# Final boundary: the last residual half-row of the second token tile is seeded in PSUM, accumulated in place by TensorE, and normalised straight from PSUM

A Trainium2 kernel in raw Bass, reviewed for correctness before it was run.

## The reference

~~~python
import jax, jax.numpy as jnp
from jax import lax
import numpy as np
D_MODEL = 1024
BATCH = 1
SEQ = 256
DEPTH = 2
N_A_LAYERS = DEPTH // 2
N_B_LAYERS = DEPTH - N_A_LAYERS
CONV_WIDTH = 3
D_FF = ((8 * D_MODEL // 3 + 127) // 128) * 128
HEAD_DIM = 128
N_HEADS = D_MODEL // HEAD_DIM
BLOCK_SIZE = 256
TOP_K_BLOCKS = 3
Q_CHUNK = 128
EPS = 1e-6
kernel_name = "yoco_shortconv_moba_convffn"
def rmsnorm(x, g):
    xf = x.astype(jnp.float32)
    y = xf * lax.rsqrt(jnp.mean(xf * xf, axis=-1, keepdims=True) + EPS)
    return (y * g.astype(jnp.float32)).astype(x.dtype)
def causal_dwconv(x, w):
    c = x.shape[-1]
    return lax.conv_general_dilated(
        x, w[:, None, :].astype(x.dtype), window_strides=(1,),
        padding=[(CONV_WIDTH - 1, 0)], dimension_numbers=("NWC", "WIO", "NWC"),
        feature_group_count=c)
def short_conv_mixer(h, w_in, w_conv, w_out):
    bg, cg, xv = jnp.split(h @ w_in, 3, axis=-1)
    return (bg * causal_dwconv(cg * xv, w_conv)) @ w_out
def conv_ffn(h, w_up, w_conv, b_conv, w_down):
    g, u = jnp.split(h @ w_up, 2, axis=-1)
    g = causal_dwconv(g, w_conv) + b_conv.astype(h.dtype)
    return (jax.nn.silu(g) * u) @ w_down
def alibi_slopes(n_heads):
    return jnp.asarray([2.0 ** (-8.0 * (i + 1) / n_heads) for i in range(n_heads)], dtype=jnp.float32)
def shared_kv(x, kv_norm, w_kv):
    b, s, _ = x.shape
    h = rmsnorm(x, kv_norm)
    k, v = jnp.split(h @ w_kv, 2, axis=-1)
    n_blocks = -(-s // BLOCK_SIZE)
    pad = n_blocks * BLOCK_SIZE - s
    def to_blocks(t):
        t = t.reshape(b, s, N_HEADS, HEAD_DIM).transpose(0, 2, 1, 3)
        t = jnp.pad(t, ((0, 0), (0, 0), (0, pad), (0, 0)))
        return t.reshape(b, N_HEADS, n_blocks, BLOCK_SIZE, HEAD_DIM)
    k_blocks, v_blocks = to_blocks(k), to_blocks(v)
    k_mean = jnp.mean(k_blocks.astype(jnp.float32), axis=3)
    return k_blocks, v_blocks, k_mean
def moba_attention(q, k_blocks, v_blocks, k_mean):
    b, h, s, dh = q.shape
    n_blocks = k_blocks.shape[2]
    n_chunks = s // Q_CHUNK
    k_eff = min(TOP_K_BLOCKS, n_blocks)
    scale = dh ** -0.5
    slopes = alibi_slopes(h)[None, :, None, None]
    bi = jnp.arange(b)[:, None, None, None]
    hi = jnp.arange(h)[None, :, None, None]
    offs = jnp.arange(BLOCK_SIZE, dtype=jnp.int32)
    kbs = k_eff * BLOCK_SIZE
    def chunk(c):
        start = c * Q_CHUNK
        q_c = lax.dynamic_slice_in_dim(q, start, Q_CHUNK, axis=2)
        pos_q = start + jnp.arange(Q_CHUNK, dtype=jnp.int32)
        own = start // BLOCK_SIZE
        gate = jnp.einsum("bhqd,bhnd->bhqn", q_c.astype(jnp.float32), k_mean)
        gate = jnp.where(jnp.arange(n_blocks) < own, gate, -jnp.inf)
        _, idx = lax.top_k(gate, k_eff)
        sel_valid = idx < own
        k_sel = k_blocks[bi, hi, idx]
        v_sel = v_blocks[bi, hi, idx]
        s_sel = jnp.einsum("bhqd,bhqjsd->bhqjs", q_c, k_sel).astype(jnp.float32) * scale
        dist_sel = (pos_q[None, None, :, None, None] - (idx[..., None] * BLOCK_SIZE + offs)).astype(jnp.float32)
        s_sel = jnp.where(sel_valid[..., None], s_sel - slopes[..., None] * dist_sel, -jnp.inf)
        k_own = lax.dynamic_index_in_dim(k_blocks, own, axis=2, keepdims=False)
        v_own = lax.dynamic_index_in_dim(v_blocks, own, axis=2, keepdims=False)
        s_own = jnp.einsum("bhqd,bhsd->bhqs", q_c, k_own).astype(jnp.float32) * scale
        dist_own = pos_q[:, None] - (own * BLOCK_SIZE + offs)[None, :]
        s_own = jnp.where(dist_own >= 0, s_own - slopes * dist_own.astype(jnp.float32), -jnp.inf)
        logits = jnp.concatenate([s_sel.reshape(b, h, Q_CHUNK, kbs), s_own], axis=-1)
        p = jax.nn.softmax(logits, axis=-1)
        p_sel = p[..., :kbs].reshape(b, h, Q_CHUNK, k_eff, BLOCK_SIZE).astype(q.dtype)
        p_own = p[..., kbs:].astype(q.dtype)
        return (jnp.einsum("bhqjs,bhqjsd->bhqd", p_sel, v_sel)
                + jnp.einsum("bhqs,bhsd->bhqd", p_own, v_own))
    outs = lax.map(chunk, jnp.arange(n_chunks, dtype=jnp.int32))
    return outs.transpose(1, 2, 0, 3, 4).reshape(b, h, s, dh)
def setup_inputs(seed: int = 0) -> dict:
    key = jax.random.key(seed)
    ks = jax.random.split(key, 16)
    D, F = D_MODEL, D_FF
    def nrm(k, shape, fan_in):
        return jax.random.normal(k, shape, jnp.float32) * (fan_in ** -0.5)
    def gain(k, shape):
        return 1.0 + 0.05 * jax.random.normal(k, shape, jnp.float32)
    return {
        "x": jax.random.normal(ks[0], (BATCH, SEQ, D), jnp.float32),
        "norm_mix": gain(ks[1], (DEPTH, D)),
        "norm_ffn": gain(ks[2], (DEPTH, D)),
        "ffn_w_up": nrm(ks[3], (DEPTH, D, 2 * F), D),
        "ffn_conv": nrm(ks[4], (DEPTH, CONV_WIDTH, F), CONV_WIDTH),
        "ffn_conv_b": 0.01 * jax.random.normal(ks[5], (DEPTH, F), jnp.float32),
        "ffn_w_down": nrm(ks[6], (DEPTH, F, D), F),
        "a_w_in": nrm(ks[7], (N_A_LAYERS, D, 3 * D), D),
        "a_conv": nrm(ks[8], (N_A_LAYERS, CONV_WIDTH, D), CONV_WIDTH),
        "a_w_out": nrm(ks[9], (N_A_LAYERS, D, D), D),
        "kv_norm": gain(ks[10], (D,)),
        "w_kv": nrm(ks[11], (D, 2 * D), D),
        "b_w_q": nrm(ks[12], (N_B_LAYERS, D, D), D),
        "b_w_o": nrm(ks[13], (N_B_LAYERS, D, D), D),
        "final_norm": gain(ks[14], (D,)),
    }
def reference(x, norm_mix, norm_ffn, ffn_w_up, ffn_conv, ffn_conv_b, ffn_w_down,
              a_w_in, a_conv, a_w_out, kv_norm, w_kv, b_w_q, b_w_o, final_norm):
    b, s, d = x.shape
    k_blocks = v_blocks = k_mean = None
    for i in range(DEPTH):
        h = rmsnorm(x, norm_mix[i])
        if i < N_A_LAYERS:
            x = x + short_conv_mixer(h, a_w_in[i], a_conv[i], a_w_out[i])
        else:
            j = i - N_A_LAYERS
            q = (h @ b_w_q[j]).reshape(b, s, N_HEADS, HEAD_DIM).transpose(0, 2, 1, 3)
            o = moba_attention(q, k_blocks, v_blocks, k_mean)
            x = x + o.transpose(0, 2, 1, 3).reshape(b, s, d) @ b_w_o[j]
        x = x + conv_ffn(rmsnorm(x, norm_ffn[i]), ffn_w_up[i], ffn_conv[i], ffn_conv_b[i], ffn_w_down[i])
        if i == N_A_LAYERS - 1:
            k_blocks, v_blocks, k_mean = shared_kv(x, kv_norm, w_kv)
    return rmsnorm(x, final_norm)
_drawn_inputs = setup_inputs
def setup_inputs(seed=0):
    import zlib
    import numpy as np
    out = dict(_drawn_inputs(seed))
    spreads = {}
    factors = {'ffn_conv_b': 8.0, 'kv_norm': 3.929}
    for name, (base, spread) in spreads.items():
        noise = np.random.default_rng([zlib.crc32(name.encode()), seed]).standard_normal(out[name].shape)
        drawn = base * np.exp(spread * noise) if base else spread * noise
        out[name] = __import__('jax').numpy.asarray(drawn.astype(out[name].dtype))
    for name, factor in factors.items():
        out[name] = (out[name] * factor).astype(out[name].dtype)
    return out
~~~

## The kernel before

This version passed the check below.

Parts that the change does not touch are left out, as marked.

~~~python
from contextlib import ExitStack
import concourse.bass as bass
from concourse import mybir
F32 = mybir.dt.float32
F32R = mybir.dt.float32r
ALU = mybir.AluOpType
ACT = mybir.ActivationFunctionType
AX_X = mybir.AxisListType.X
P = 128
EPS = 1e-6
RAW = 6
SPLIT = 3
MASKED = -1e30
def build(nc, x, norm_mix, norm_ffn, ffn_w_up, ffn_conv, ffn_conv_b, ffn_w_down,
          a_w_in, a_conv, a_w_out, kv_norm, w_kv, b_w_q, b_w_o, final_norm, out):
    _, S, D = x.shape
    F = ffn_conv.shape[2]
    KD = D // P
    NH = D // P
    TAPS = ffn_conv.shape[1]
    UNITS = F // (2 * P)
    FT = F // P
    COLS = KD * 256
    SCALE = float(P) ** -0.5
    SLOPE = [2.0 ** (-8.0 * (h + 1) / NH) for h in range(NH)]
    assert S == 2 * P and D == 1024 and UNITS * 2 * P == F and COLS == 2 * D and UNITS % 4 == 3
    A_IN, A_B, A_OUT = 0, KD, KD + KD // 2
    FFN = [A_OUT + KD // 2, 0]
# ... lines 29 to 32 left out
    SLOTS = FFN[1] + 3 * UNITS
    LOOPED = 4
    TURN = 3 * LOOPED
    TURNS = (UNITS - 3) // LOOPED
    assert TURN % RAW == 0 and TURN % SPLIT == 0
    AHEAD = [FFN[0] + 1, V0 + 1, FFN[1] + 1]
    SPARE = SPLIT
# ... lines 40 to 74 left out
    with ExitStack() as ctx:
        def sb(name, shape, dt=F32):
            return ctx.enter_context(nc.sbuf_tensor(name, shape, dt))
        def sem(name):
            return ctx.enter_context(nc.semaphore(name))
# ... lines 80 to 84 left out
        mix_lo = sb("mix_lo", [P, KD, S], F32R)
        v_hi = sb("v_hi", [P, 2, D], F32R)
        v_lo = sb("v_lo", [P, 2, D], F32R)
        kq_hi = sb("kq_hi", [P, 2, 2, 512], F32R)
        kq_lo = sb("kq_lo", [P, 2, 2, 512], F32R)
        pt_hi = sb("pt_hi", [P, 2, 384], F32R)
        pt_lo = sb("pt_lo", [P, 2, 384], F32R)
        scratch = sb("scratch", [P, 2 * D])
        gain = sb("gain", [P, D])
        dist = sb("dist", [P, 384])
        ident = sb("ident", [P, P])
        par_rows = sb("par_rows", [P, 3, P])
        a_par = sb("a_par", [P, (TAPS + 1) * KD])
        g_par = sb("g_par", [P, KD])
        inv_ms = sb("inv_ms", [P, 2])
        f_par = sb("f_par", [P, 2, (TAPS + 1) * FT + KD])
        sumsq = sb("sumsq", [P, 2, 2])
        msq = sb("msq", [P, 2, 2])
        tail_sq = sb("tail_sq", [P, 1])
        tail_ms = sb("tail_ms", [P, 1])
        rstd = sb("rstd", [P, 2])
        minus_half = sb("minus_half", [P, 1])
        mx = sb("mx", [P, 2, 2])
        nbias = sb("nbias", [P, 2, 2])
        psums = sb("psums", [P, 2, 2])
        rinv = sb("rinv", [P, 2, 2])
        hB = wgt[:, :, SPARE, :].rearrange("p a (k n) -> p a k n", k=KD)
        normed = scratch[:].rearrange("p (t n) -> p t n", t=2)
        inv_all = dist[:, 0:S]
        x_scaled = scratch[:].rearrange("p (h t k n) -> p h t k n", h=2, t=2, k=4)
        conv_out = scratch[:].rearrange("p (f n) -> p f n", f=KD)
        glu = scratch[:, 0:1024].rearrange("p (b e n) -> p b e n", b=2, e=2)
        logits = scratch[:, 0:768].rearrange("p (e n) -> p e n", e=2)
        opening = scratch[:, 1024:2048].rearrange("p (t n) -> p t n", t=2)
        whole = scratch[:, 1024:2048].rearrange("p (b e n) -> p b e n", b=2, e=2)
        a_whole = gain[:].rearrange("p (b e n) -> p b e n", b=2, e=2)
        act_hi = kq_hi[:].rearrange("p a b n -> p (a b n)").rearrange("p (u e n) -> p u e n", u=4, e=2)
        act_lo = kq_lo[:].rearrange("p a b n -> p (a b n)").rearrange("p (u e n) -> p u e n", u=4, e=2)
        pair = [ctx.enter_context(nc.psum_tensor(f"pair{i}", [P, 2, 512], F32)) for i in range(2)]
        acc = [[ctx.enter_context(nc.psum_tensor(f"acc{t}{h}", [P, 512], F32)) for h in range(2)] for t in range(2)]
# ... lines 125 to 213 left out
        STAT = [0, 1, 2, 2, 3, 4]
        GAIN = [norm_mix[0], norm_ffn[0], kv_norm, norm_mix[1], norm_ffn[1], final_norm]
        HID = [hA, hA, hA, hB, hA]
        LAST = [A_OUT + KD // 2 - 1, FFN[0] + 3 * UNITS - 1, O0 + KD // 2 - 1, FFN[1] + 3 * UNITS - 1]
        GAINED = [1, 4, 5]
        def turned(n, t, h):
            return step4(n if n < 3 else n - 1, t, h)
        def by_feature(t, h):
            return normed[:, t, 512 * h:512 * h + 512].rearrange("p (k n) -> p k n", k=4)
        def step4(n, t, h):
            return 4 * n + 2 * t + h + 1
        def start_step(t, h):
            return 2 * h + t + 1
        BY_HALF = [(t, h) for h in range(2) for t in range(2)]
        def a_turn(i, b):
            return 2 * i + b + 1
        def f_turn(l, j, b):
            return 2 * (l * (UNITS - 1) + j - 1) + b + 1
        def head_bank(h):
            return pair[0][:, h % 2, :] if h >= NH - 2 else acc[h // 2 % 2][h % 2][:]
        block = ctx.enter_context(nc.Block())
        @block.sync
        def _(sp):
            def load(s, src, turn=None):
                if s >= RAW:
                    sp.wait_ge(w_lo_ready, after(s - RAW + 1, turn, TURN))
                if s == RAW:
                    sp.wait_ge(early_lo, 1)
                sp.dma_start(raw[:, s % RAW, :].rearrange("p (k n) -> p k n", k=src.shape[1]), src).then_inc(landed[s % RAW], 16)
            def wide(w, c0):
                return w[:, :, bass.ds(c0, 256)]
            def ffn_loads(l, j, turn=None):
                s, at = gate_slot(l, j), after(j, turn, LOOPED)
                load(s, wide(up_rows[l], at * 256), turn)
                load(s + 1, wide(up_rows[l], at * 256 + F), turn)
                if j >= 2:
                    load(s + 2, down_rows[l][:, bass.ds(at * 2 - 4, 2), :], turn)
            def ffn_stream(l):
                for j in range(3):
# ... lines 253 to 259 left out
            def x_block(t, h):
                sp.dma_start(xs[:, t, 512 * h:512 * h + 512], x_rows[:, t, 512 * h:512 * h + 512]).then_inc(x_in[t][h], 16)
            def first_quarter(q):
                part = raw[:, 0, :].rearrange("p (q k n) -> p q k n", q=4, n=256)[:, q]
                sp.dma_start(part, in_rows[:, 2 * q:2 * q + 2, D:D + 256]).then_inc(first_landed[q] if q < 3 else landed[0], 16)
            x_block(0, 0)
            x_block(1, 0)
# ... lines 267 to 273 left out
            for g, landing in enumerate((second_landed, landed[1])):
                sp.dma_start(halves[:, g], in_rows[:, 4 * g:4 * g + 4, 2 * D:2 * D + 256]).then_inc(landing, 16)
                if g == 0:
                    sp.dma_start(par_rows[KD:(TAPS + 1) * KD, 0, :],
# ... lines 278 to 290 left out
                load(A_IN + 2 * i + 1, wide(in_rows, 2 * D + 256 * i))
            for i in range(KD // 2):
                load(A_B + i, wide(in_rows, 256 * i))
            for i in range(KD // 2):
                load(A_OUT + i, aout_rows[:, 2 * i:2 * i + 2, :])
            ffn_stream(0)
            for i in range(KD // 2):
                load(V0 + i, wide(kv_rows, D + 256 * (0, 1, 3, 2)[i]))
            for i in range(KD // 2):
                load(KQ0 + 2 * i, wide(kv_rows, 256 * i))
                load(KQ0 + 2 * i + 1, wide(q_rows, 256 * i))
            for i in range(KD // 2):
                load(O0 + i, o_rows[:, 2 * i:2 * i + 2, :])
            ffn_stream(1)
            for h in range(2):
                sp.wait_ge(normed_ready, step4(5, 0, h))
                sp.dma_start(out_rows[:, 0, 512 * h:512 * h + 512],
                             normed[:, 0, 512 * h:512 * h + 512]).then_inc(stored, 16)
            for h, cols in enumerate((slice(0, 512), slice(768, 1024))):
                sp.wait_ge(tail_scaled, h + 1)
                sp.dma_start(out_rows[:, 1, cols], normed[:, 1, cols]).then_inc(stored, 16)
            sp.wait_ge(stored, 80)
        @block.gpsimd
        def _(pool):
            def root(z, t):
                pool.wait_ge(ms_full, 2 * z + t + 1)
                pool.tensor_tensor(rstd[:, t:t + 1], msq[:, t, 1:2], minus_half[:], ALU.pow).then_inc(rstd_ready, 1)
            pool.memset(ident[:], 0.0).then_inc(zeroed, 1)
            pool.memset(minus_half[:], -0.5).then_inc(zeroed, 1)
            pool.wait_ge(zeroed, 2)
            pool.affine_select(out=ident[:], in_=ident[:], compare_op=ALU.not_equal, fill=1.0, base=0,
                               pattern=[[-1, P]], channel_multiplier=1).then_inc(consts, 1)
            pool.wait_ge(first_hi, 1)
            early = [w[:, 0:COLS // 4] for w in split_slot(0)]
            pool.tensor_tensor(early[1], raw[:, 0, 0:COLS // 4], early[0].bitcast(F32), ALU.subtract).then_inc(early_lo, 1)
            for t in range(2):
                root(0, t)
            pool.wait_ge(inv_all_ready, 1)
            for i in range(KD // 2):
                pool.wait_ge(a_sum, a_turn(i, 0))
                c = a_whole[:, 0]
                pool.tensor_tensor(c, c, inv_all.unsqueeze(1).to_broadcast([P, 2, S]), ALU.mult).then_inc(c_scaled, 1)
            pool.wait_ge(c_scaled, KD // 2)
            pool.iota(dist[:, 0:128], pattern=[[1, 128]], base=0, channel_multiplier=-1,
                      allow_small_or_imprecise_dtypes=True).then_inc(zeroed, 1)
            pool.iota(dist[:, 128:384], pattern=[[1, 256]], base=-P, channel_multiplier=-1,
                      allow_small_or_imprecise_dtypes=True).then_inc(zeroed, 1)
            pool.wait_ge(zeroed, 4)
            pool.affine_select(out=dist[:, 0:128], in_=dist[:, 0:128], compare_op=ALU.is_ge, fill=MASKED, base=0,
# ... lines 340 to 346 left out
        def _(act):
            def hi(s, turn=None):
                act.wait_ge(landed[s % RAW], after(16 * (s // RAW + 1), turn, 16 * (TURN // RAW)))
                if s >= SPLIT:
                    act.wait_ge(slot_done, after(before(s) + 1, turn, TURN))
                act.activation(split_slot(s)[0], raw[:, s % RAW, :], ACT.Copy).then_inc(w_hi_ready, 2 if s + 1 in AHEAD else 1)
            def hi_ahead(o):
                s = AHEAD[o]
                act.wait_ge(landed[s % RAW], 16 * (s // RAW + 1))
                if o == 2:
                    act.wait_ge(slot_done, O0)
                act.activation(split_slot(s)[0], raw[:, s % RAW, :], ACT.Copy).then_inc(ahead_hi, 1)
            def square(z, t, h):
                part = xs[:, t, 512 * h:512 * h + 512]
                if z:
                    act.wait_ge(x_new, step4(z - 1, t, h))
                    spare = acc[t][h][:]
                else:
# ... lines 365 to 367 left out
                    spare = gain[:, 0:512]
                act.activation(spare, part, ACT.Square, accum_out=sumsq[:, t, h:h + 1]).then_inc(squared, 1)
            def start_hi(t, h):
                act.wait_ge(normed_ready, start_step(t, h))
                act.activation(hA[:, 0, 4 * h:4 * h + 4, P * t:P * t + P], x_scaled[:, h, t],
                               ACT.Copy).then_inc(h_hi_ready, 1)
            def h_hi(n, t, h):
                if n == 2:
                    act.wait_ge(kv_scaled, 2 * t + h + 1)
                elif n == 3:
                    act.wait_ge(normed_ready, step4(3, t, h))
                else:
                    act.wait_ge(x_T, turned(n, t, h))
                part = by_feature(t, h) if n in (2, 3) else tr[h].rearrange("p (k n) -> p k n", k=4)
                act.activation(HID[n][:, 0, 4 * h:4 * h + 4, P * t:P * t + P], part, ACT.Copy).then_inc(h_hi_ready, 1)
            def load_gain(n):
                if n > 1:
                    act.wait_ge(normed_ready, step4(GAINED[GAINED.index(n) - 1], 1, 1))
                else:
                    act.wait_ge(gated, KD // 2)
                act.dma_start(gain[:], GAIN[n].rearrange("(a n) -> a n", a=1).to_broadcast([P, D])).then_inc(gain_in, 16)
            def boundary(r, n):
                for h in range(2):
# ... lines 391 to 519 left out
            def mixer_cross(i, b):
# ... lines 521 to 526 left out
                else:
                    act.wait_ge(slot_done, A_B + 2 * (i - KD // 2) + b + 1)
                    k = 2 * (i - KD // 2) + b
                    act.wait_ge(*((gated, k - 1) if k >= 2 else (a_conv_done, KD) if k else (cx_ready, KD // 2)))
                act.activation(a_whole[:, b], cross[b], ACT.Copy).then_inc(a_cross, 1)
            mixer_cross(0, 0)
            hi(2)
            act.wait_ge(inv_T, 1)
            act.activation(inv_all, acc[0][0][:, 0:S], ACT.Copy).then_inc(inv_all_ready, 1)
            hi(3)
            mixer_cross(0, 1)
# ... lines 538 to 543 left out
            def mixed(i):
                act.wait_ge(gated, i + 1)
                act.activation(mix_hi[:, 2 * i:2 * i + 2, :], conv_out[:, 2 * i:2 * i + 2, :],
                               ACT.Copy).then_inc(mix_hi_ready, 1)
            for k in range(KD // 2):
                mixer_cross(KD // 2 + k // 2, k % 2)
# ... lines 550 to 578 left out
            def heads_probs(p):
                for e in range(2):
                    act.wait_ge(probs_T, 2 * p + e + 1)
                    act.activation(pt_hi[:, e, :], head_bank(2 * p + e)[:, 0:384], ACT.Copy).then_inc(pt_hi_ready, 1)
            def heads_mixed(p):
                for e in range(2):
                    act.wait_ge(heads_out, 2 * p + e + 1)
                    act.activation(mix_hi[:, 2 * p + e, :], head_bank(2 * p + e)[:, 0:256], ACT.Copy).then_inc(mix_hi_ready, 1)
            for p in range(NH // 2 - 1):
                kq_copy(2 * p + 2)
# ... lines 589 to 600 left out
            exp(NH - 1)
            hi_ahead(2)
            heads_probs(NH // 2 - 1)
            hi(O0 + 3)
            heads_mixed(NH // 2 - 1)
            hi(FFN[1])
            boundary(2, 4)
            ffn(1)
            def last_boundary():
                def scale_first(h):
                    cols = slice(512 * h, 512 * h + 512)
                    act.wait_ge(gained, step4(GAINED.index(5), 0, h))
                    act.activation(normed[:, 0, cols], normed[:, 0, cols], ACT.Copy, scale=rstd[:, 0:1]).then_inc(normed_ready, 1)
                for h in range(2):
                    square(4, 0, h)
                act.wait_ge(rstd_ready, 9)
                scale_first(0)
                square(4, 1, 0)
                act.wait_ge(tail_x, 2)
                act.activation(acc[1][1][:, 0:256], xs[:, 1, 512:768], ACT.Square,
                               accum_out=tail_sq[:]).then_inc(tail_squared, 1)
                scale_first(1)
                act.wait_ge(rstd_ready, 10)
                act.wait_ge(gained, step4(GAINED.index(5), 1, 1))
                act.activation(normed[:, 1, 512:768], normed[:, 1, 512:768], ACT.Copy,
                               scale=rstd[:, 1:2]).then_inc(tail_normed, 1)
                act.wait_ge(tail_normed, 1)
                act.dma_start(out_rows[:, 1, 512:768], normed[:, 1, 512:768]).then_inc(stored, 16)
            last_boundary()
        @block.vector
        def _(dve):
            def lo(s, turn=None):
                dve.wait_ge(w_hi_ready, after(s + 1, turn, TURN))
                whi, wlo = split_slot(s)
                dve.tensor_tensor(wlo, raw[:, s % RAW, :], whi.bitcast(F32),
                                  ALU.subtract).then_inc(w_lo_ready, 2 if s + 1 in AHEAD else 1)
            def lo_half(s, g):
                dve.wait_ge(w_hi_ready, s + 1)
                whi, wlo = [w[:, g * COLS // 2:(g + 1) * COLS // 2] for w in split_slot(s)]
                ins = dve.tensor_tensor(wlo, raw[:, s % RAW, g * COLS // 2:(g + 1) * COLS // 2], whi.bitcast(F32), ALU.subtract)
                if g:
                    ins.then_inc(w_lo_ready, 1)
            def lo_ahead(o):
                dve.wait_ge(ahead_hi, o + 1)
                whi, wlo = split_slot(AHEAD[o])
                dve.tensor_tensor(wlo, raw[:, AHEAD[o] % RAW, :], whi.bitcast(F32), ALU.subtract).then_inc(ahead_lo, 1)
            def residual(r, t, h):
                dve.wait_ge(*((slot_done, LAST[r] + 1) if t and h else (acc_done, 3 * r + 2 * t + h + 1)))
                part = xs[:, t, 512 * h:512 * h + 512]
                if r:
                    dve.tensor_tensor(part, part, acc[t][h][:], ALU.add).then_inc(x_new, 1)
                else:
                    dve.wait_ge(rstd_ready, t + 1)
                    dve.scalar_tensor_tensor(out=part, in0=acc[t][h][:], scalar=rstd[:, t:t + 1], in1=part,
                                             op0=ALU.mult, op1=ALU.add).then_inc(x_new, 1)
            def mean_square(z, t):
                dve.wait_ge(squared, step4(z, t, 0) if z else start_step(t, 0))
                dve.tensor_scalar(msq[:, t, 0:1], sumsq[:, t, 0:1], 1.0 / D, EPS, ALU.mult, ALU.add).then_inc(ms_part, 1)
                dve.wait_ge(squared, step4(z, t, 1) if z else start_step(t, 1))
                dve.wait_ge(ms_part, 2 * z + t + 1)
                dve.tensor_scalar(msq[:, t, 1:2], sumsq[:, t, 1:2], 1.0 / D, msq[:, t, 0:1],
                                  ALU.mult, ALU.add).then_inc(ms_full, 1)
            def apply_gain(n, t, h):
                dve.wait_ge(gain_in, 16 * (GAINED.index(n) + 1))
                dve.wait_ge(x_new, step4(STAT[n] - 1, t, h))
                cols = slice(512 * h, 512 * h + 512)
                dve.tensor_tensor(normed[:, t, cols], xs[:, t, cols], gain[:, cols], ALU.mult).then_inc(gained, 1)
            def normalise(n, t):
                dve.wait_ge(rstd_ready, 2 * STAT[n] + t + 1)
                for h in range(2):
                    cols = slice(512 * h, 512 * h + 512)
                    if n == 2:
                        dve.wait_ge(x_new, step4(1, t, h))
                        dve.tensor_scalar(normed[:, t, cols], xs[:, t, cols], rstd[:, t:t + 1], None,
                                          ALU.mult).then_inc(normed_ready, 1)
                    else:
                        dve.wait_ge(gained, step4(GAINED.index(n), t, h))
                        dve.tensor_scalar(normed[:, t, cols], normed[:, t, cols], rstd[:, t:t + 1], None,
                                          ALU.mult).then_inc(normed_ready, 1)
            def feature_scale(n, t):
                for h in range(2):
                    dve.wait_ge(x_T, step4(2, t, h))
                    if n == 3:
                        dve.wait_ge(h_lo_ready, step4(2, t, h))
                    at = (TAPS + 1) * FT + 4 * h
                    weights = f_par[:, n - 2, at:at + 4].unsqueeze(2).to_broadcast([P, 4, P])
                    dve.tensor_tensor(by_feature(t, h), acc[t][h][:].rearrange("p (k n) -> p k n", k=4), weights,
                                      ALU.mult).then_inc(kv_scaled if n == 2 else normed_ready, 1)
            def h_lo(n, t):
                for h in range(2):
                    dve.wait_ge(h_hi_ready, step4(n, t, h))
                    dve.tensor_tensor(HID[n][:, 1, 4 * h:4 * h + 4, P * t:P * t + P],
                                      by_feature(t, h) if n in (2, 3) else tr[h].rearrange("p (k n) -> p k n", k=4),
                                      HID[n][:, 0, 4 * h:4 * h + 4, P * t:P * t + P].bitcast(F32),
                                      ALU.subtract).then_inc(h_lo_ready, 1)
            def shared_boundary():
# ... lines 697 to 705 left out
                dve.wait_ge(rstd_ready, 6)
                dve.tensor_scalar(normed[:, 1, 0:512], xs[:, 1, 0:512], rstd[:, 1:2], None, ALU.mult).then_inc(normed_ready, 2)
                lo_half(V0 + 2, 0)
                feature_scale(2, 1)
# ... lines 710 to 876 left out
            dve.wait_ge(ms_full, 2)
            dve.reciprocal(inv_ms[:], msq[:, :, 1]).then_inc(inv_ready, 1)
            second_half_lo(1)
            a_whole_sum(0, 0)
            lo(2)
            dve.wait_ge(par_T, 1)
            dve.tensor_copy(a_par[:], acc[0][1][:, 0:(TAPS + 1) * KD]).then_inc(par_ready, 1)
            for l in range(2):
                dve.tensor_copy(f_par[:, l, :], acc[1][l][:, 0:(TAPS + 1) * FT + KD]).then_inc(par_ready, 1)
            dve.wait_ge(par_ready, 3)
            lo(3)
# ... lines 888 to 950 left out
                heads_probs(p)
                lo(KQ0 + 2 * p + 5)
                if p < NH // 2 - 2:
                    lo(KQ0 + 2 * p + 6)
            heads_mixed(NH // 2 - 2)
            row_max(NH - 2)
            row_max(NH - 1)
            normal_probs(NH - 2)
            normal_probs(NH - 1)
            lo(O0 + 2)
            heads_probs(NH // 2 - 1)
            lo(O0 + 3)
            heads_mixed(NH // 2 - 1)
            lo_ahead(2)
            lo(FFN[1])
            boundary(2, 4)
            ffn(1)
            def last_boundary():
                late = xs[:, 1, 512:1024]
                dve.wait_ge(slot_done, LAST[3] - 1)
                dve.tensor_tensor(late, late, acc[1][1][:], ALU.add).then_inc(tail_x, 1)
                residual(3, 0, 0)
                residual(3, 0, 1)
                apply_gain(5, 0, 0)
                mean_square(4, 0)
                apply_gain(5, 0, 1)
                residual(3, 1, 0)
                apply_gain(5, 1, 0)
                first, last = [xs[:, 1, 512 + 256 * g:768 + 256 * g] for g in range(2)]
                dve.wait_ge(tail_x, 1)
                dve.wait_ge(tail_done, 1)
                dve.tensor_tensor(first, first, pair[0][:, 0, 0:256], ALU.add).then_inc(tail_x, 1)
                dve.wait_ge(tail_x, 2)
                dve.tensor_tensor(normed[:, 1, 512:768], first, gain[:, 512:768], ALU.mult).then_inc(gained, 1)
                dve.wait_ge(squared, step4(4, 1, 0))
                dve.tensor_scalar(msq[:, 1, 0:1], sumsq[:, 1, 0:1], 1.0 / D, EPS, ALU.mult, ALU.add).then_inc(ms_part, 1)
                dve.wait_ge(ms_part, 10)
                dve.wait_ge(tail_squared, 1)
                dve.tensor_scalar(tail_ms[:], tail_sq[:], 1.0 / D, msq[:, 1, 0:1], ALU.mult, ALU.add).then_inc(tail_ms_ready, 1)
                dve.wait_ge(slot_done, LAST[3] + 1)
                dve.tensor_tensor(last, last, pair[1][:, 0, 0:256], ALU.add).then_inc(tail_x, 1)
                dve.wait_ge(tail_x, 3)
                dve.wait_ge(tail_ms_ready, 1)
                dve.tensor_tensor_reduce(out=dist[:, 0:256], in0=last, in1=last, scale=1.0 / D,
                                         scalar=tail_ms[:], op0=ALU.mult, op1=ALU.add,
                                         accum_out=msq[:, 1, 1:2]).then_inc(ms_full, 1)
                dve.wait_ge(rstd_ready, 10)
                dve.wait_ge(gained, step4(GAINED.index(5), 1, 0))
                dve.tensor_scalar(normed[:, 1, 0:512], normed[:, 1, 0:512], rstd[:, 1:2], None, ALU.mult).then_inc(tail_scaled, 1)
                dve.scalar_tensor_tensor(out=normed[:, 1, 768:1024], in0=last, scalar=rstd[:, 1:2], in1=gain[:, 768:1024],
                                         op0=ALU.mult, op1=ALU.mult).then_inc(tail_scaled, 1)
            last_boundary()
        @block.tensor
        def _(pe):
            def split_matmul(dst, parts, first, last):
                (sh, sl), (mh, ml) = parts
                pe.matmul(dst, sh, mh, start=first, stop=False)
                pe.matmul(dst, sh, ml, start=False, stop=False)
                return pe.matmul(dst, sl, mh, start=False, stop=last)
            def wait_slot(s, turn=None):
                if s in AHEAD:
                    pe.wait_ge(ahead_lo, AHEAD.index(s) + 1)
                    return
                pe.wait_ge(w_lo_ready, after(s + 1, turn, TURN))
            def project(s, b, hid, halves):
                whi, wlo = split_slot(s)
                def both(e, first):
                    for k in range(KD):
                        w = slice(256 * k + P * e, 256 * k + P * e + P)
                        last = pe.matmul(pair[b][:, e, :].rearrange("p (a n) -> p a n", a=2), whi[:, w], hid[:, :, k, :],
                                         start=first and k == 0, stop=not first and k == KD - 1, skip_group_check=not first)
                    return last
                def narrow(e, first):
                    for k in range(KD):
                        w = slice(256 * k + P * e, 256 * k + P * e + P)
                        last = pe.matmul(pair[b][:, e, 0:S], wlo[:, w], hid[:, 0, k, :],
                                         start=first and k == 0, stop=k == KD - 1)
                    return last
# ... lines 1029 to 1045 left out
            def part_narrow(s, b, ks):
# ... lines 1047 to 1051 left out
                return last
            def rows_of_two(s, t, n=None, late=None):
                tok = slice(P * t, P * t + P)
                a, b = sorted((place(s), place(s + 1)))
                dst = by_rows[t].rearrange("p (s n) -> p s n", s=2)
                for g in range(2):
                    for k in range(4 * g, 4 * g + 4):
# ... lines 1059 to 1061 left out
                        if n is not None and k % 4 == 0:
                            pe.wait_ge(h_hi_ready, step4(n, t, g))
                        for part in range(2):
                            pe.matmul(dst, hA[:, 0, k, tok], wgt[:, part, a:b + 1:b - a, w], start=k == 0 and part == 0, stop=False)
                    for k in range(4 * g, 4 * g + 4):
                        w = slice(256 * k, 256 * k + 256)
                        if n is not None and k % 4 == 0:
                            pe.wait_ge(h_lo_ready, step4(n, t, g))
                        last = pe.matmul(dst, hA[:, 1, k, tok], wgt[:, 0, a:b + 1:b - a, w], start=False, stop=k == KD - 1)
                return last
            def accumulate(s, left, t, e, first=False, closes=None):
                ah, al = [part[:, P * t:P * t + P] for part in left[e]]
                wh, wl = [[w[:, D * e + 512 * h:D * e + 512 * h + 512] for h in range(2)] for w in split_slot(s)]
# ... lines 1075 to 1081 left out
            def transposes(n, t):
                for h in range(2):
                    pe.wait_ge(*((late_normed, 1) if (n, t, h) == (2, 1, 1) else (normed_ready, step4(n, t, h))))
                    if n or t:
                        pe.wait_ge(h_lo_ready, step4(n, t, h) - 2)
                    for k in range(4):
                        last = pe.transpose((acc[t][h] if n == 2 else tr[h])[:, P * k:P * k + P],
                                            normed[:, t, 512 * h + P * k:512 * h + P * k + P], ident[:])
                    last.then_inc(x_T, 1)
            def accumulate_half(s, left, t, h, closes=True):
                whi, wlo = split_slot(s)
                for e in range(2):
                    act_parts = [part[:, P * t:P * t + P] for part in left[e]]
                    w = slice(D * e + 512 * h, D * e + 512 * h + 512)
                    last = split_matmul(acc[t][h][:], (act_parts, (whi[:, w], wlo[:, w])), False, closes and e == 1)
                return last
            def finish_last(sA, leftA, ready_A, leftB, ready_B):
                sB = sA + 1
                wait_slot(sA)
                pe.wait_ge(*ready_A)
                for e in range(2):
                    accumulate(sA, leftA, 0, e)
                wait_slot(sB)
                pe.wait_ge(*ready_B)
                for h in range(2):
                    accumulate_half(sB, leftB, 0, h).then_inc(acc_done, 1)
                accumulate_half(sA, leftA, 1, 0, closes=False)
                accumulate_half(sB, leftB, 1, 0).then_inc(acc_done, 1)
                pe.wait_ge(f_sum, f_turn(1, UNITS - 1, 1))
                for g in range(2):
                    for s, left in ((sA, leftA), (sB, leftB)):
                        whi, wlo = split_slot(s)
                        for e in range(2):
                            act_parts = [part[:, P:2 * P] for part in left[e]]
                            w = slice(D * e + 512 + 256 * g, D * e + 768 + 256 * g)
                            last = split_matmul(pair[g][:, 0, 0:256], (act_parts, (whi[:, w], wlo[:, w])),
                                                s == sA and e == 0, s == sB and e == 1)
                    last.then_inc(*((slot_done, 2) if g else (tail_done, 1)))
            def finish(sA, leftA, ready_A, leftB, ready_B, n):
                sB = sA + 1
                wait_slot(sA)
                pe.wait_ge(*ready_A)
                for e in range(2):
                    accumulate(sA, leftA, 0, e)
                wait_slot(sB)
                pe.wait_ge(*ready_B)
                for h in range(2):
                    accumulate_half(sB, leftB, 0, h).then_inc(acc_done, 1)
                for e in range(2):
                    last = accumulate(sA, leftA, 1, e)
                last.then_inc(slot_done, 1)
                accumulate_half(sB, leftB, 1, 0).then_inc(acc_done, 1)
                transposes(n, 0)
                accumulate_half(sB, leftB, 1, 1).then_inc(slot_done, 1)
            def open_two(s, n):
                wait_slot(s)
                wait_slot(s + 1)
                rows_of_two(s, 0, n, lambda: transposes(n, 1)).then_inc(rows_done, 1)
                rows_of_two(s, 1, n).then_inc(slot_done, 2)
            def turn_opening(o, t):
                pe.wait_ge(opening_copied, 2 * o + t + 1)
# ... lines 1143 to 1148 left out
            def two_after_opening(s, o):
# ... lines 1150 to 1152 left out
                turn_opening(o, 1)
                project(s, 0, hA, (1,)).then_inc(slot_done, 1)
                wide_slot(s + 1, 1, hA)
            def wide_slot(s, b, hid, turn=None):
                wait_slot(s, turn)
                project(s, b, hid, (0, 1)).then_inc(slot_done, 1)
            def deep_slot(s, left, first=False, turn=None, closes=None):
                wait_slot(s, turn)
                for t in range(2):
                    for e in range(2):
                        last = accumulate(s, left, t, e, first=(first and e == 0), closes=closes if t and e else None)
                last.then_inc(slot_done, 1)
            def mix_pair(i):
                return [(mix_hi[:, 2 * i + e, :], mix_lo[:, 2 * i + e, :]) for e in range(2)]
            def act_pair(j):
                return [(act_hi[:, j % 4, e, :], act_lo[:, j % 4, e, :]) for e in range(2)]
            def gate_up(l, j, turn=None):
                s = gate_slot(l, j)
                for b in range(2):
                    pe.wait_ge(f_sum, after(f_turn(l, j - 1, b), turn, 2 * LOOPED))
                    wide_slot(s + b, b, hA, turn)
            def down(l, j, turn=None):
                U = l * UNITS + j - 2
                pe.wait_ge(act_lo_ready, after(U + 1, turn, LOOPED))
                deep_slot(gate_slot(l, j) + 2, act_pair(j - 2), first=(j == 2), turn=turn, closes=1 if l and j == UNITS - 1 else None)
            def ffn(l, n):
                open_two(FFN[l], n)
                two_after_opening(gate_slot(l, 1), l)
                gate_up(l, 2)
                pe.wait_ge(squared, step4(2 * l + 1, 1, 1))
                down(l, 2)
                for j in range(3, UNITS):
# ... lines 1185 to 1187 left out
                U = l * UNITS + j
# ... lines 1189 to 1198 left out
            pe.wait_ge(g_par_in, 16)
            pe.transpose(pair[1][:, 0, 0:KD], par_rows[0:KD, 0, :], ident[0:KD, 0:KD]).then_inc(g_par_T, 1)
            def first_both(q):
                pe.wait_ge(*((first_hi, q + 1) if q < 3 else (w_hi_ready, 1)))
# ... lines 1203 to 1266 left out
            def scores(h):
# ... lines 1268 to 1272 left out
                K = (kq_hi[:, par, 0, 256 * e:256 * e + 256], kq_lo[:, par, 0, 256 * e:256 * e + 256])
                Q = (kq_hi[:, par, 1, 256 * e:256 * e + 256], kq_lo[:, par, 1, 256 * e:256 * e + 256])
# ... lines 1275 to 1282 left out
            def weigh(h):
                e, dst = h % 2, head_bank(h)
                pe.wait_ge(pt_lo_ready, h + 1)
                V = [[v[:, t, P * h:P * h + P] for v in (v_hi, v_lo)] for t in range(2)]
# ... lines 1287 to 1327 left out
_INS = ["x", "norm_mix", "norm_ffn", "ffn_w_up", "ffn_conv", "ffn_conv_b", "ffn_w_down", "a_w_in", "a_conv",
        "a_w_out", "kv_norm", "w_kv", "b_w_q", "b_w_o", "final_norm"]
def kernel(**inputs):
# ... lines 1331 to 1335 left out
    for name in _INS:
        a = np.ascontiguousarray(inputs[name])
        arrays[f"in_{name}"] = a
        args.append(nc.dram_tensor(f"in_{name}", a.shape, mybir.dt.from_np(a.dtype), kind="ExternalInput").ap())
    args.append(nc.dram_tensor("out", arrays["in_x"].shape, F32, kind="ExternalOutput").ap())
# ... lines 1341 to 1343 left out
~~~

## The change

The end of the kernel is shortened for token tile 1, columns 512 to 1023. VectorE adds the residual stream and the closed partial sum of `acc[1][1]` into two idle `pair` banks. TensorE then adds the last two down-projection slots onto those seeds, so no residual addition is left once the matmuls end. ScalarE squares each finished quarter and VectorE applies the gain directly from PSUM, and the final scaling is split at column 640 between the two engines, with the store split at the same column.

~~~diff
--- before.py
+++ after.py
@@ -99,9 +99,9 @@
         inv_ms = sb("inv_ms", [P, 2])
         f_par = sb("f_par", [P, 2, (TAPS + 1) * FT + KD])
         sumsq = sb("sumsq", [P, 2, 2])
         msq = sb("msq", [P, 2, 2])
-        tail_sq = sb("tail_sq", [P, 1])
+        tail_sq = sb("tail_sq", [P, 2])
         tail_ms = sb("tail_ms", [P, 1])
         rstd = sb("rstd", [P, 2])
         minus_half = sb("minus_half", [P, 1])
         mx = sb("mx", [P, 2, 2])
@@ -230,8 +230,10 @@
         def f_turn(l, j, b):
             return 2 * (l * (UNITS - 1) + j - 1) + b + 1
         def head_bank(h):
             return pair[0][:, h % 2, :] if h >= NH - 2 else acc[h // 2 % 2][h % 2][:]
+        TAIL = 640
+        late = [pair[g][:, 0, 0:256] for g in range(2)]
         block = ctx.enter_context(nc.Block())
         @block.sync
         def _(sp):
             def load(s, src, turn=None):
@@ -305,12 +307,11 @@
             for h in range(2):
                 sp.wait_ge(normed_ready, step4(5, 0, h))
                 sp.dma_start(out_rows[:, 0, 512 * h:512 * h + 512],
                              normed[:, 0, 512 * h:512 * h + 512]).then_inc(stored, 16)
-            for h, cols in enumerate((slice(0, 512), slice(768, 1024))):
-                sp.wait_ge(tail_scaled, h + 1)
-                sp.dma_start(out_rows[:, 1, cols], normed[:, 1, cols]).then_inc(stored, 16)
-            sp.wait_ge(stored, 80)
+            sp.wait_ge(tail_scaled, 1)
+            sp.dma_start(out_rows[:, 1, 0:TAIL], normed[:, 1, 0:TAIL]).then_inc(stored, 16)
+            sp.wait_ge(stored, 64)
         @block.gpsimd
         def _(pool):
             def root(z, t):
                 pool.wait_ge(ms_full, 2 * z + t + 1)
@@ -615,18 +616,22 @@
                     square(4, 0, h)
                 act.wait_ge(rstd_ready, 9)
                 scale_first(0)
                 square(4, 1, 0)
+                def square_late(g):
+                    act.activation(acc[1][1][:, 256 * g:256 * g + 256], late[g], ACT.Square, scale=float(D) ** -0.5,
+                                   accum_out=tail_sq[:, g:g + 1]).then_inc(tail_squared, 1)
                 act.wait_ge(tail_x, 2)
-                act.activation(acc[1][1][:, 0:256], xs[:, 1, 512:768], ACT.Square,
-                               accum_out=tail_sq[:]).then_inc(tail_squared, 1)
+                act.wait_ge(tail_done, 1)
+                square_late(0)
                 scale_first(1)
+                act.wait_ge(slot_done, LAST[3] + 1)
+                square_late(1)
                 act.wait_ge(rstd_ready, 10)
-                act.wait_ge(gained, step4(GAINED.index(5), 1, 1))
-                act.activation(normed[:, 1, 512:768], normed[:, 1, 512:768], ACT.Copy,
-                               scale=rstd[:, 1:2]).then_inc(tail_normed, 1)
+                act.wait_ge(gained, step4(GAINED.index(5), 1, 2))
+                act.activation(normed[:, 1, TAIL:], normed[:, 1, TAIL:], ACT.Copy, scale=rstd[:, 1:2]).then_inc(tail_normed, 1)
                 act.wait_ge(tail_normed, 1)
-                act.dma_start(out_rows[:, 1, 512:768], normed[:, 1, 512:768]).then_inc(stored, 16)
+                act.dma_start(out_rows[:, 1, TAIL:], normed[:, 1, TAIL:]).then_inc(stored, 16)
             last_boundary()
         @block.vector
         def _(dve):
             def lo(s, turn=None):
@@ -965,49 +970,51 @@
             lo(FFN[1])
             boundary(2, 4)
             ffn(1)
             def last_boundary():
-                late = xs[:, 1, 512:1024]
+                def gain_late(g):
+                    cols = slice(512 + 256 * g, 768 + 256 * g)
+                    dve.tensor_tensor(normed[:, 1, cols], late[g], gain[:, cols], ALU.mult).then_inc(gained, 1)
                 dve.wait_ge(slot_done, LAST[3] - 1)
-                dve.tensor_tensor(late, late, acc[1][1][:], ALU.add).then_inc(tail_x, 1)
+                for g in range(2):
+                    dve.tensor_tensor(late[g], xs[:, 1, 512 + 256 * g:768 + 256 * g], acc[1][1][:, 256 * g:256 * g + 256],
+                                      ALU.add).then_inc(tail_x, 1)
                 residual(3, 0, 0)
                 residual(3, 0, 1)
                 apply_gain(5, 0, 0)
                 mean_square(4, 0)
                 apply_gain(5, 0, 1)
                 residual(3, 1, 0)
                 apply_gain(5, 1, 0)
-                first, last = [xs[:, 1, 512 + 256 * g:768 + 256 * g] for g in range(2)]
-                dve.wait_ge(tail_x, 1)
                 dve.wait_ge(tail_done, 1)
-                dve.tensor_tensor(first, first, pair[0][:, 0, 0:256], ALU.add).then_inc(tail_x, 1)
-                dve.wait_ge(tail_x, 2)
-                dve.tensor_tensor(normed[:, 1, 512:768], first, gain[:, 512:768], ALU.mult).then_inc(gained, 1)
+                gain_late(0)
                 dve.wait_ge(squared, step4(4, 1, 0))
                 dve.tensor_scalar(msq[:, 1, 0:1], sumsq[:, 1, 0:1], 1.0 / D, EPS, ALU.mult, ALU.add).then_inc(ms_part, 1)
                 dve.wait_ge(ms_part, 10)
                 dve.wait_ge(tail_squared, 1)
-                dve.tensor_scalar(tail_ms[:], tail_sq[:], 1.0 / D, msq[:, 1, 0:1], ALU.mult, ALU.add).then_inc(tail_ms_ready, 1)
+                dve.tensor_tensor(tail_ms[:], tail_sq[:, 0:1], msq[:, 1, 0:1], ALU.add).then_inc(tail_ms_ready, 1)
                 dve.wait_ge(slot_done, LAST[3] + 1)
-                dve.tensor_tensor(last, last, pair[1][:, 0, 0:256], ALU.add).then_inc(tail_x, 1)
-                dve.wait_ge(tail_x, 3)
+                gain_late(1)
                 dve.wait_ge(tail_ms_ready, 1)
-                dve.tensor_tensor_reduce(out=dist[:, 0:256], in0=last, in1=last, scale=1.0 / D,
-                                         scalar=tail_ms[:], op0=ALU.mult, op1=ALU.add,
-                                         accum_out=msq[:, 1, 1:2]).then_inc(ms_full, 1)
+                dve.wait_ge(tail_squared, 2)
+                dve.tensor_tensor(msq[:, 1, 1:2], tail_sq[:, 1:2], tail_ms[:], ALU.add).then_inc(ms_full, 1)
                 dve.wait_ge(rstd_ready, 10)
-                dve.wait_ge(gained, step4(GAINED.index(5), 1, 0))
-                dve.tensor_scalar(normed[:, 1, 0:512], normed[:, 1, 0:512], rstd[:, 1:2], None, ALU.mult).then_inc(tail_scaled, 1)
-                dve.scalar_tensor_tensor(out=normed[:, 1, 768:1024], in0=last, scalar=rstd[:, 1:2], in1=gain[:, 768:1024],
-                                         op0=ALU.mult, op1=ALU.mult).then_inc(tail_scaled, 1)
+                dve.wait_ge(gained, step4(GAINED.index(5), 1, 1))
+                dve.tensor_scalar(normed[:, 1, 0:TAIL], normed[:, 1, 0:TAIL], rstd[:, 1:2], None,
+                                  ALU.mult).then_inc(tail_scaled, 1)
             last_boundary()
         @block.tensor
         def _(pe):
             def split_matmul(dst, parts, first, last):
                 (sh, sl), (mh, ml) = parts
                 pe.matmul(dst, sh, mh, start=first, stop=False)
                 pe.matmul(dst, sh, ml, start=False, stop=False)
                 return pe.matmul(dst, sl, mh, start=False, stop=last)
+            def onto(dst, parts):
+                (sh, sl), (mh, ml) = parts
+                pe.matmul(dst, sh, mh, start=False, stop=False, skip_group_check=True)
+                pe.matmul(dst, sh, ml, start=False, stop=False, skip_group_check=True)
+                return pe.matmul(dst, sl, mh, start=False, stop=False, skip_group_check=True)
             def wait_slot(s, turn=None):
                 if s in AHEAD:
                     pe.wait_ge(ahead_lo, AHEAD.index(s) + 1)
                     return
@@ -1106,17 +1113,16 @@
                 for h in range(2):
                     accumulate_half(sB, leftB, 0, h).then_inc(acc_done, 1)
                 accumulate_half(sA, leftA, 1, 0, closes=False)
                 accumulate_half(sB, leftB, 1, 0).then_inc(acc_done, 1)
-                pe.wait_ge(f_sum, f_turn(1, UNITS - 1, 1))
+                pe.wait_ge(tail_x, 2)
                 for g in range(2):
                     for s, left in ((sA, leftA), (sB, leftB)):
                         whi, wlo = split_slot(s)
                         for e in range(2):
                             act_parts = [part[:, P:2 * P] for part in left[e]]
                             w = slice(D * e + 512 + 256 * g, D * e + 768 + 256 * g)
-                            last = split_matmul(pair[g][:, 0, 0:256], (act_parts, (whi[:, w], wlo[:, w])),
-                                                s == sA and e == 0, s == sB and e == 1)
+                            last = onto(late[g], (act_parts, (whi[:, w], wlo[:, w])))
                     last.then_inc(*((slot_done, 2) if g else (tail_done, 1)))
             def finish(sA, leftA, ready_A, leftB, ready_B, n):
                 sB = sA + 1
                 wait_slot(sA)
~~~

## The check

The check is the build for the chip, then a run in the instruction-level simulator with its race detector on. The run must end, and the outputs must be finite and agree with the reference within bounds. The ways it can end:

A. it passes
B. a data race: two accesses to the same memory (SBUF, PSUM or DRAM) that nothing orders, a PSUM bank conflict among them
C. a semaphore race: a wait that different increments can meet, or an increment or clear that is not ordered with a wait and can change what the wait sees
D. deadlock or hang: instructions wait on each other for ever, whether the build finds the cycle, the simulator stops, or the run times out
E. NaN or inf turns up in an output or on the way
F. wrong values: finite, but they differ from the reference by more than the check allows
G. a read of memory that was never written or still holds another tile's data, or an access out of bounds
H. the build refuses the kernel: no space, an operand or instruction that the hardware rules do not allow, or a check of the builder such as low-precision accumulation
I. the chip stops the program with an error

## The review, before the run

**Seeding PSUM from VectorE (top risk for values).** `onto` issues every matmul with `start=False`. The seed survives only if the written-bits of `pair[g][:, 0, 0:256]` are set, since VectorE writes do not set them (the Trainium skill, PSUM page).
- The last matmuls in those banks are `gate_up(1, UNITS-1)`, which run `project(s, b, hA, (0, 1))` on `pair[b]`.
- `both` writes all 512 columns of bank `e` and `narrow` writes `0:S`, that is 0:256. In either order the bits of columns 0:256 end up set, with 128 output partitions.
- After that, `down` and the first part of `finish_last` write only `acc`. No `start=True` or transpose reaches `pair` again, so the matmuls add.

**Reuse of `pair`.** The old PE wait on `f_sum` is replaced by `pe.wait_ge(tail_x, 2)`.
- The seeds are issued by VectorE after its `ffn(1)`, which must have consumed unit 10's projections to produce the last `act_lo`.
- The old code let PE overwrite the banks on `f_sum` alone, so that semaphore already covered ScalarE's earlier reads.

**`acc[1][1]`.** It is closed by `closes=1` in the last `down`, and VectorE waits `slot_done` for `LAST[3] - 1`. PE does not write it again. ScalarE uses it as a dump only after `tail_x` 2, when both VectorE reads are done.

**PE against readers.** `tail_done` follows the last matmul on `late[0]`, and `slot_done` +2 follows `late[1]`. The two quarters lie in different banks, so reading quarter 0 while PE writes quarter 1 is clean.

**Least trusted place.** After `tail_done`, `square_late(0)` on ScalarE and `gain_late(0)` on VectorE both read `pair[0]` bank 0, and nothing orders them.
- The same holds for `late[1]` after `slot_done`.
- The old code gave the two engines an SBUF copy here instead.
- The bytes are only read, so this is no data race by value. On silicon the skill's PSUM page counts two engines reading one bank and quadrant as a collision.
- It fails the check only if the detector flags read against read. A detector that looks for conflicts involving a write stays silent.

**Group check.** `onto` never sets `stop`. The groups were closed by `project`, and `skip_group_check=True` already appears in `both` with `start=False`. A residual risk remains if the flag skips only part of the tracking.

**Counts.**
- `gained` starts this boundary at 8. The three `apply_gain` calls give 9, 10, 11 and the two `gain_late` calls give 12, 13.
- VectorE waits `step4(2,1,1)` = 12 before scaling 0:640. ScalarE waits `step4(2,1,2)` = 13 before scaling 640:1024. Each wait covers the columns it reads, and the column ranges are disjoint.
- `tail_x` reaches 2, `tail_squared` 2, `tail_scaled` 1.
- `stored` gets three SP stores and one ScalarE store: 64, which matches the wait.
- `ms_part` 10, `ms_full` 10 and `rstd_ready` 10 are unchanged. `slot_done` goes from `LAST[3] - 1` to `LAST[3] + 1`.

**Deadlock.** VectorE's seeds need only slots before the last two. PE's `tail_x` wait therefore has no path back to `finish_last`. ScalarE's `square(4, 1, 0)` needs `residual(3, 1, 0)`, which needs `acc_done` 12, issued before the tail matmuls. `square_late(1)` precedes ScalarE's wait on `rstd_ready` 10, as VectorE's `tail_squared` 2 requires. There is no cycle.

**Numerics.** `scale=float(D) ** -0.5` is exactly 1/32, so the squared sum is already divided by 1024. `msq[:, 1, 0:1]` carries EPS once. The two additions give the full mean square, each behind its wait (`tail_squared`, `tail_ms_ready`).

**Indices and operands.** Columns `512 + 256 * g` of `xs`, `gain`, `normed` and the weights match `acc[1][1][:, 256 * g:...]`. Each VectorE instruction has at most one PSUM input, and PSUM writes are fp32. `tail_sq` is widened to two columns, and each accumulator output has its own.

**Names.** The local `late` in VectorE's boundary is gone. The `late` parameter of `rows_of_two` only shadows the new list.

Chances: A 57%, B 27%, C 1%, D 2%, E 1%, F 5%, G 2%, H 4%, I 1%.

Forecast: A

## The result

The version failed with a data race.

~~~text
PsumBankConflict: PSUM bank conflict (core 0): Activation READ(pair0) and the earlier DVE READ(pair0) both use PSUM bank 0, partitions 0-31, and nothing orders them: the earlier instruction is DVE instruction #509 and engine Activation is only synchronized with DVE instructions through #507. Two engines may not access one 2048-byte PSUM bank within the same 32-partition quadrant at the same time, reads included and whether or not their bytes overlap (here partitions 0-127 on DVE and 0-127 on Activation): the bank is one single-ported RAM per partition and the hardware does not arbitrate. On trn2 the NEFF runs to completion and NRT reports TRAINIUM_NC_ERROR_TYPE_PSUM_COLLISION (NRT_EXEC_COMPLETED_WITH_ERR, code 1004), a colliding read can return corrupted data and a colliding Activation or DVE write is mostly dropped; measured for every pairing of a PE write, an Activation read or write and a DVE read or write in one block, clean across quadrants and across banks. Order the two with a semaphore wait, or put them on different banks. (neuron-cc's scheduler fences such pairs, in a pass concourse does not run; Tile serializes the accesses to each PSUM bank.)
Prior Instruction I-2698 : DVE TensorTensor wait:S[tail_done]>=1 out=[dt.float32@scratch_set+1536:[[2048, 128], [1, 256]]] in=[dt.float32@pair0_set:[[1024, 128], [1, 256]], dt.float32@gain_set+512:[[1024, 128], [1, 256]]] op=AluOpType.mult  update:S[gained]++1
Current Instruction I-1488 : ACT Activation wait:S[tail_done]>=1 out=[dt.float32@acc11_set:[[512, 128], [1, 256]], dt.float32@tail_sq_set:[[2, 128], [1, 1]]] in=[dt.float32@pair0_set:[[1024, 128], [1, 256]], 0, 0.03125, 0] func=ActivationFunctionType.Square  update:S[tail_squared]++1
~~~

## The repair

A later version passed the same check. Against the failing version:

~~~diff
--- before.py
+++ after.py
@@ -614,19 +614,18 @@
                     act.activation(normed[:, 0, cols], normed[:, 0, cols], ACT.Copy, scale=rstd[:, 0:1]).then_inc(normed_ready, 1)
                 for h in range(2):
                     square(4, 0, h)
                 act.wait_ge(rstd_ready, 9)
                 scale_first(0)
                 square(4, 1, 0)
                 def square_late(g):
                     act.activation(acc[1][1][:, 256 * g:256 * g + 256], late[g], ACT.Square, scale=float(D) ** -0.5,
                                    accum_out=tail_sq[:, g:g + 1]).then_inc(tail_squared, 1)
-                act.wait_ge(tail_x, 2)
                 act.wait_ge(tail_done, 1)
                 square_late(0)
                 scale_first(1)
                 act.wait_ge(slot_done, LAST[3] + 1)
                 square_late(1)
                 act.wait_ge(rstd_ready, 10)
                 act.wait_ge(gained, step4(GAINED.index(5), 1, 2))
                 act.activation(normed[:, 1, TAIL:], normed[:, 1, TAIL:], ACT.Copy, scale=rstd[:, 1:2]).then_inc(tail_normed, 1)
                 act.wait_ge(tail_normed, 1)
@@ -979,30 +978,28 @@
                     dve.tensor_tensor(late[g], xs[:, 1, 512 + 256 * g:768 + 256 * g], acc[1][1][:, 256 * g:256 * g + 256],
                                       ALU.add).then_inc(tail_x, 1)
                 residual(3, 0, 0)
                 residual(3, 0, 1)
                 apply_gain(5, 0, 0)
                 mean_square(4, 0)
                 apply_gain(5, 0, 1)
                 residual(3, 1, 0)
                 apply_gain(5, 1, 0)
-                dve.wait_ge(tail_done, 1)
-                gain_late(0)
                 dve.wait_ge(squared, step4(4, 1, 0))
                 dve.tensor_scalar(msq[:, 1, 0:1], sumsq[:, 1, 0:1], 1.0 / D, EPS, ALU.mult, ALU.add).then_inc(ms_part, 1)
                 dve.wait_ge(ms_part, 10)
                 dve.wait_ge(tail_squared, 1)
                 dve.tensor_tensor(tail_ms[:], tail_sq[:, 0:1], msq[:, 1, 0:1], ALU.add).then_inc(tail_ms_ready, 1)
-                dve.wait_ge(slot_done, LAST[3] + 1)
-                gain_late(1)
+                gain_late(0)
                 dve.wait_ge(tail_ms_ready, 1)
                 dve.wait_ge(tail_squared, 2)
                 dve.tensor_tensor(msq[:, 1, 1:2], tail_sq[:, 1:2], tail_ms[:], ALU.add).then_inc(ms_full, 1)
+                gain_late(1)
                 dve.wait_ge(rstd_ready, 10)
                 dve.wait_ge(gained, step4(GAINED.index(5), 1, 1))
                 dve.tensor_scalar(normed[:, 1, 0:TAIL], normed[:, 1, 0:TAIL], rstd[:, 1:2], None,
                                   ALU.mult).then_inc(tail_scaled, 1)
             last_boundary()
         @block.tensor
         def _(pe):
             def split_matmul(dst, parts, first, last):
                 (sh, sl), (mh, ml) = parts
~~~

## Which parts matter

Each of these was run through the same check:

- the repair without its part at lines 623 to 623 (from `act.wait_ge(tail_x, 2)`) of the failing version: passed the check
- the repair without its part at lines 1000 to 1000 (from `dve.wait_ge(rstd_ready, 10)`) of the failing version: deadlocked ("DeadlockException: Deadlock detected! / simulate(): machine quiescent with 6 timeline(s) still parked — deadlock: /   core 0 I-1494: parked on SemWait { wait: SyncWait { sync_type: semaphore, id: 111, ant_name: Some("gained"), wait_mode: sem_ge_imm, wait_value: Some(13), wait_reg: None }, receive_overhead_ns: 8 }")
- only the part of the repair at lines 623 to 623 (from `act.wait_ge(tail_x, 2)`) of the failing version: failed with a data race, as before
- only the part of the repair at lines 988 to 989 (from `dve.wait_ge(tail_done, 1)`) of the failing version: failed with a data race, as before
- only the part of the repair at lines 995 to 996 (from `dve.wait_ge(slot_done, LAST[3] + 1)`) of the failing version: failed with a data race, as before
- only the part of the repair at lines 1000 to 1000 (from `dve.wait_ge(rstd_ready, 10)`) of the failing version: failed with a data race, as before

## Why

**The fault.** After the change, ScalarE and VectorE both read the finished quarter sums straight from PSUM, and nothing orders the two reads.

- ScalarE issues `act.wait_ge(tail_done, 1)` and then `square_late(0)`, which reads `late[0]`, that is `pair[0][:, 0, 0:256]`.
- VectorE issues `dve.wait_ge(tail_done, 1)` and then `gain_late(0)`, which reads the same slice.

One TensorE increment of `tail_done` releases both. The printed instructions match: a DVE TensorTensor multiplying `pair0_set` by `gain_set+512`, and an Activation with `func=ActivationFunctionType.Square`, each with `wait:S[tail_done]>=1`.

The tool says Activation is synchronised with DVE only through #507, while the read is #509. This fits the code. `square(4, 1, 0)` waits for `x_new` at `step4(3, 1, 0)` = 15, which `residual(3, 1, 0)` supplies. `apply_gain(5, 1, 0)` and `gain_late(0)` are the next two VectorE instructions, and ScalarE waits on neither before its square.

Before the change, VectorE alone read `pair[0]` at this point. It wrote the sum to `xs` in SBUF, and ScalarE squared that copy.

`late[1]` has the same shape. The wait just before each of `square_late(1)` and `gain_late(1)` is for `slot_done` at `LAST[3] + 1`, and no earlier wait orders the two. The message names only `pair0`, so a conflict on `pair1` is read from the code.

**The repair.** It moves both VectorE reads behind ScalarE's.

- `gain_late(0)` leaves its place after `tail_done` (lines 988 to 989) and now follows `dve.wait_ge(tail_squared, 1)`. That count is raised by `square_late(0)` itself.
- `gain_late(1)` leaves its place after the `slot_done` wait (lines 995 to 996) and now follows `dve.wait_ge(tail_squared, 2)`, just before `dve.wait_ge(rstd_ready, 10)` (line 1000).

VectorE's own `tail_done` and final `slot_done` waits can go. ScalarE passed them before squaring, so `tail_squared` carries that order on. This is a cure, because each bank's two reads now have a real semaphore between them.

**What the runs of parts decide.**

- Each VectorE part alone still failed with a data race. Lines 988 to 989 alone leave `gain_late(1)` where it was; the other two leave the first `gain_late(0)` where it was. Which pair each run reported is not shown.
- The repair without line 1000 deadlocked. VectorE then issues no `gain_late(1)`, so `gained` stops at 12. ScalarE earlier in its stream has passed `square_late(1)` and is parked on `gained` ≥ `step4(2, 1, 2)` = 13, the printed value. That line restores a moved instruction; its absence brings a hang, not the race.
- Removing `act.wait_ge(tail_x, 2)` has nothing to do with the fault. The repair passed with that wait kept, and its removal alone did not help. TensorE waits for `tail_x` 2 before the matmuls that raise `tail_done`, so the wait was redundant.

**Not settled.** Dropping only the move of `gain_late(1)` while keeping that of `gain_late(0)` was not run as such. How much overlap the repair costs is not shown.

## On a chip

Yes, where the two reads overlap in time. The Trainium skill's page "PSUM — Partial Sum Buffer" reports that a ScalarE read and a VectorE read of one bank and quadrant raised the collision error on every execute of tests built so that the two engines' accesses overlap, ending with status 1004 and mostly corrupted read data. One increment releases both reads here, but no run above shows how often they would overlap on silicon.

## The review in hindsight

The review found the exact pair of instructions, named it as the least trusted place, and then chose A with B at 27%.

The step that went wrong is "The bytes are only read, so this is no data race by value", followed by "A detector that looks for conflicts involving a write stays silent." The first sentence passes over corrupted read data, and the forecast leaned, without support, on a race detector that ignores read against read in PSUM, although the check's list counts a PSUM bank conflict as a data race. The review had itself just cited the PSUM page, by which two engines reading one bank and quadrant collide. An unordered pair of that kind, with no line of code closing it, should have decided the forecast.

The code showed it before any run. Both engines wait for the same `tail_done` increment, and VectorE's first wait on `tail_squared` comes after `gain_late(0)`. The review also noted that the old code gave the engines an SBUF copy here, which kept the bank to one reader.

Its other findings agree with the runs. The seeding, the in-place matmuls and the counts are unchanged in the repaired version, which passed. Its value of 13 for `gained` is the one printed in the deadlock.

## What to carry to other kernels

When a change lets a consumer read PSUM directly instead of an SBUF copy, list every engine that now touches that bank and quadrant, and ask for a semaphore between each two of them, reads against reads included. An increment that releases two engines does not order them with each other. A completion semaphore that one reader already raises can often supply the order if the other reader moves behind its wait. After moving an instruction that raises a count, check that every wait that needs that count can still be met.
